# A change to a kernel

A Trainium2 kernel in raw Bass. Each change is traced through the code before it is run; then its result is given, and at the end why.

## The inputs

From the reference program:

~~~python
D_MODEL = 1024
BATCH = 1
SEQ = 256
DEPTH = 2
N_HEADS = 16
HEAD_DIM = D_MODEL // N_HEADS
N_MIXERS = 2
GRID_W = 64
NA_ROWS = 8
NA_COLS = 16
DIL_GROUPS = ((128, 1), (512, 4), (2048, 16))
N_GROUPS = len(DIL_GROUPS)
BAND_BLOCK = 128
D_FF = -(-8 * D_MODEL // (3 * 256)) * 256
RMS_EPS = 1e-6
NEG_INF = -1e30
N_A_LAYERS = (DEPTH + 1) // 2
N_B_LAYERS = DEPTH // 2
MEM_LEN = 256
EPS = 1e-6
N_NORMS = 8
D_FF_2 = 2816
RW_HEADS = 8
RW_HEAD_DIM = 64
RW_WIDTH = RW_HEADS * RW_HEAD_DIM
RW_DECAY_RANK = 64
RW_AAA_RANK = 64
RW_GATE_RANK = 128
RW_LN_EPS = 64e-5
RW_SIZES = (RW_WIDTH, RW_WIDTH, RW_WIDTH, RW_DECAY_RANK, RW_AAA_RANK, RW_GATE_RANK)
RW_IN = 3 * RW_WIDTH + RW_DECAY_RANK + RW_AAA_RANK + RW_GATE_RANK
RT_HEADS = 4
RT_KEY_DIM = 128
RT_VAL_DIM = 128
RT_WIDTH = RT_HEADS * RT_VAL_DIM
RT_CHUNK = 128
RT_ROPE_BASE = 10000.0
RT_SIZES = (RT_HEADS * RT_KEY_DIM, RT_HEADS * RT_KEY_DIM, RT_WIDTH, RT_WIDTH)
RT_IN = 2 * RT_HEADS * RT_KEY_DIM + 2 * RT_WIDTH
def setup_inputs(seed=0):
    out = dict(first_inputs(seed))
    for name, value in second_inputs(seed + 1).items():
        if name != "x":
            out[name + "_2"] = value
    return out
def setup_inputs(seed=0):
    import zlib
    import numpy as np
    out = dict(_drawn_inputs(seed))
    spreads = {}
    factors = {'mem_norm_g_2': 3.376,
     'rw_w2_2': 3.726,
     'rw_a0_2': 3.626,
     'rw_k_k_2': 2.827,
     'rw_ln_g_2': 6.831,
     'rw_ln_b_2': 6.542,
     'rt_gn_g_2': 6.495,
     'rt_gn_b_2': 6.355,
     'dsa_q_norm_g_2': 6.546,
     'dsa_kv_norm_g_2': 8.0,
     'sc_conv_b_2': 55.553}
    for name, (base, spread) in spreads.items():
        noise = np.random.default_rng([zlib.crc32(name.encode()), seed]).standard_normal(out[name].shape)
        drawn = base * np.exp(spread * noise) if base else spread * noise
        out[name] = __import__('jax').numpy.asarray(drawn.astype(out[name].dtype))
    for name, factor in factors.items():
        out[name] = (out[name] * factor).astype(out[name].dtype)
    return out
~~~

## The kernel

This version passes the check below. Parts that the changes do not touch are left out, as marked.

~~~python
from contextlib import ExitStack
import numpy as np
import concourse.bass as bass
from concourse import mybir
P = 128
D = 1024
T = 256
KT = D // P
FF = 2816
FT = FF // P
CHUNK = 2048
HEADS, HD = 16, 64
EPS = 1e-6
F32 = mybir.dt.float32
F32R = mybir.dt.float32r
I32 = mybir.dt.int32
ALU = mybir.AluOpType
ACT = mybir.ActivationFunctionType
AXX = mybir.AxisListType.X
STAGES = (
    ("na", 0), ("ffn", 0), ("dil", 0), ("ffn", 1),
    ("ffn", 2), ("rwrt", 0), ("xa", 0), ("ffn", 3),
    ("ffn", 4), ("dsa", 0), ("xa", 1), ("ffn", 5),
)
VECS = [(f"{s}{i}_{w}", KT) for s, i in STAGES for w in ("pre", "post")] + [
    ("mem_g", 8), ("mu", 14), ("w0", 4), ("a0", 4), ("k_k", 4), ("k_a", 4), ("r_k", 4), ("ln_g", 4), ("ln_b", 4),
    ("gn_g", 4), ("gn_b", 4), ("qn", 2), ("kvn", 1), ("cw0", 4), ("cw1", 4), ("cw2", 4), ("cb", 4),
]
VCOL = {}
NV = 0
for _n, _w in VECS:
    VCOL[_n] = NV
    NV += _w
RT_H = 4
CONSTS = [("ident", 128), ("ones", 128), ("blk", 128), ("swap", 128), ("slopes", 16), ("na_mask", 64),
          ("dist", 1024), ("rot_c", 256), ("rot_s", 256), ("decay", 2048), ("amask", 512), ("levels", 768),
          ("scan", 256), ("causal", 512)]
CCOL = {}
NC_ = 0
# ... lines 40 to 46 stand in the diff
for _n, _w in SMALLS:
    SCOL[_n] = (SMALL_N, _w)
    SMALL_N += _w
def small_parts(w):
    two = lambda a: a.reshape(2, P, 512).transpose(1, 0, 2).reshape(P, 1024)
    return {"wa2": np.concatenate([w["rw_w2_2"][0], w["rw_a2_2"][0]], axis=0), "g2": w["rw_g2_2"][0],
            "uq": two(w["dsa_w_uq_2"][0].reshape(256, 512)), "qi": two(w["dsa_w_qi_2"][0].reshape(256, 512)),
            "uk": w["dsa_w_uk_2"][0].reshape(4, P, P).transpose(1, 0, 2).reshape(P, 512),
            "uv": w["dsa_w_uv_2"][0].transpose(1, 0, 2).reshape(P, 512)}
def proj_chunks(kind):
    return {"na": 12, "ffn": FT, "dil": 36, "rwrt": 15, "xa": 6, "dsa": 9}[kind]
def out_tiles(kind):
    return {"na": 8, "ffn": FT, "dil": 8, "rwrt": 8, "xa": 4, "dsa": 8}[kind]
def n_chunks(stages):
    return sum(proj_chunks(k) + out_tiles(k) // 2 for k, _ in stages)
def build_program(nc, stages, wstream, xin, memin, vecs_d, consts_d, rpb, small, out):
    NCH = n_chunks(stages)
    with ExitStack() as ctx:
        def sb(name, shape, dt=F32):
            return ctx.enter_context(nc.sbuf_tensor(name, shape, dt))
        sems = {}
        def sem(name):
            if name not in sems:
                sems[name] = ctx.enter_context(nc.semaphore(name))
            return sems[name]
        NORM = {"sq": KT, "hi": KT, "lo": KT, "st": 1, "mv": 1, "rs": 1, "bc": 1, "rb": 1}
        attn = lambda units, groups: {**{n: units for n in ("s", "sm", "p", "pn", "pt", "pts", "pv")}, "od": groups}
        ADDS = {"ffn": {n: FT for n in ("th", "a", "m", "hi2", "lo2")}, "na": {**attn(32, 8), "oh": 8},
                "dil": {**attn(32, 8), "oh": 8}, "xa": {**attn(8, 4), "oh": 4}, "dsa": attn(16, 8), "rwrt": {}}
        base, count = {}, {}
        def shares(tag, group, adds):
            for n, by in adds.items():
                base[tag, n] = (f"{group}_{n}", count.get((group, n), 0))
                count[group, n] = base[tag, n][1] + by
        for s_, (kind_, _) in enumerate(stages):
            shares(f"s{s_}pre", "pre", {**NORM, "x": KT if s_ else 0})
            shares(f"s{s_}", "ffn" if kind_ == "ffn" else "attn", ADDS[kind_])
            if kind_ == "xa":
                shares(f"s{s_}m", "mem", {**NORM, "n": KT, "ld": 16})
            shares(f"s{s_}post", "post", {"sq": KT, "st": 1, "mv": 1, "rs": 1, "bc": 1, "rb": 1, "ob": 3})
        shares("end", "pre", {"x": KT})
        def sg(tag, n):
            return sem(base[tag, n][0] if (tag, n) in base else f"{tag}_{n}")
        def at(tag, n, value):
            return sg(tag, n), value + (base[tag, n][1] if (tag, n) in base else 0)
        xT = sb("xT", [P, KT, T])
        xh = sb("xh", [P, KT, T], F32R)
        xl = sb("xl", [P, KT, T], F32R)
        raw = sb("raw", [P, 3, CHUNK])
        whi = sb("whi", [P, 3, CHUNK], F32R)
        wlo = sb("wlo", [P, 3, CHUNK], F32R)
        vecs = sb("vecs", [P, NV])
        cst = sb("cst", [P, 3 * 128 + 16])
        rB = sb("rB", [P, T])
        rP = sb("rP", [P, T])
        rsc = sb("rsc", [P, 4])
        nt = sb("nt", [P, 16])
        power = sb("power", [P, 4])
        sm = sb("sm", [P, 16])
        Sb = sb("Sb", [P, 2, 512])
        PTb = sb("PTb", [P, 2, 512])
        ar_at = -(-nc.sbuf_base // 64) * 64
        AR = nc.alloc_sbuf_tensor_at("AR", [P, 2 * FT, T], F32R, offset=ar_at)
        FS = (nc.sbuf_usable_end - ar_at - 16 * T * 4) // 4 // 16 * 16
        F0 = nc.alloc_sbuf_tensor_at("F0", [P, FS], F32, offset=ar_at + 16 * T * 4)
        ident = cst[:, 0:128]
        ones = cst[:, 128:256]
        blk = cst[:, 256:384]
        slopes = cst[:, 384:400]
        acc = [ctx.enter_context(nc.psum_tensor(f"acc{i}", [P, 512], F32)) for i in range(4)]
        pj = [ctx.enter_context(nc.psum_tensor(f"pj{i}", [P, 512], F32)) for i in range(3)]
        mb = ctx.enter_context(nc.psum_tensor("mb", [P, 512], F32))
        def v(name, k):
            return vecs[:, VCOL[name] + k:VCOL[name] + k + 1]
        def c_dram(name):
            a, n = CCOL[name]
            return consts_d[:, a:a + n]
        def arena():
            at = [0]
            def take(*shape):
                n = int(np.prod(shape))
                a = F0[:, at[0]:at[0] + n]
                at[0] += n
                assert at[0] <= FS, (at[0], FS)
                if len(shape) == 2:
                    a = a.rearrange("p (a b) -> p a b", b=shape[1])
                elif len(shape) == 3:
                    a = a.rearrange("p (a b c) -> p a b c", b=shape[1], c=shape[2])
                elif len(shape) == 4:
                    a = a.rearrange("p (a b c d) -> p a b c d", b=shape[1], c=shape[2], d=shape[3])
                return a
            return take
        w_raw = [sem(f"w_raw{j}") for j in range(3)]
        w_hi = sem("w_hi")
        w_lo = sem("w_lo")
        w_used = sem("w_used")
        pj_free = sem("pj_free")
        x_in = [sem(f"x_in{i}") for i in range(2)]
        vchain = sem("vchain")
        class Walk:
            def __init__(self):
                self.g = 0
                self.p = 0
        def chunk_loop(eng, w, n, body, peel=0, is_proj=False, last=False):
            g0, p0 = w.g, w.p
            for c in range(peel):
                body(c, g0 + c, (g0 + c) % 3, (g0 + c) // 3, p0 + c, (p0 + c) % 3)
            rest = n - peel
            q = max(0, (rest - 3) // 3) if last else rest // 3
            c0 = peel
            if q > 1:
                with eng.Fori(0, q) as i:
                    for j in range(3):
                        s = c0 + j
                        body(i * 3 + s, i * 3 + (g0 + s), (g0 + s) % 3, i + (g0 + s) // 3,
                             i * 3 + (p0 + s), (p0 + s) % 3)
                c0 += 3 * q
            for c in range(c0, n):
                body(c, g0 + c, (g0 + c) % 3, (g0 + c) // 3, p0 + c, (p0 + c) % 3)
            w.g += n
            if is_proj:
                w.p += n
        def mm3(o, slot, b, k_hi, k_lo, first, last, inc=None):
            wh = whi[:, slot, b * P:(b + 1) * P]
            wl = wlo[:, slot, b * P:(b + 1) * P]
            nc.tensor.matmul(o, wh, k_hi, start=first, stop=False, skip_group_check=True)
            nc.tensor.matmul(o, wh, k_lo, start=False, stop=False, skip_group_check=True)
            return nc.tensor.matmul(o, wl, k_hi, start=False, stop=last, skip_group_check=True)
        def mm3t(o, wh, wl, k_hi, k_lo, first, last):
            nc.tensor.matmul(o, k_hi, wh, start=first, stop=False, skip_group_check=True)
            nc.tensor.matmul(o, k_lo, wh, start=False, stop=False, skip_group_check=True)
            return nc.tensor.matmul(o, k_hi, wl, start=False, stop=last, skip_group_check=True)
        after_chunk = []
        mid_tile = []
        split_tag = []
        def tile_fm(bank, half, slot, hs=xh, ls=xl, off=0, lofs=0):
            first_of = split_tag.pop() if split_tag else None
            for k in range(KT):
                if first_of:
                    nc.tensor.wait_ge(*at(first_of, "lo", k + 1))
                last = mm3(bank[:, half * T:(half + 1) * T], slot, half * KT + k, hs[:, off + k, :], ls[:, lofs + k, :],
                           k == 0, k == KT - 1)
                if mid_tile and half == 1 and k == KT // 2:
                    mid_tile.pop()()
            return last
        def pair_tm(bank, slot, hs=xh, ls=xl, off=0, lofs=0):
            for t in range(2):
                tt = slice(t * P, (t + 1) * P)
                for k in range(KT):
# ... lines 196 to 201 stand in the diff
                tt = slice(t * P, (t + 1) * P)
                for k in range(KT):
                    wk = slice((half * KT + k) * P, (half * KT + k) * P + n)
                    last = mm3t(bank[:, half * T + t * P:half * T + t * P + n], whi[:, slot, wk], wlo[:, slot, wk],
                                xh[:, k, tt], xl[:, k, tt], k == 0, k == KT - 1)
            return last
        n_v = [0]
        def link(dve, ins):
            n_v[0] += 1
            ins.then_inc(vchain, 1)
            dve.wait_ge(vchain, n_v[0])
        def rsqrt(dve, y, x, n, tmp, tmi):
            link(dve, nc.vector.tensor_scalar(tmi.bitcast(I32), x.bitcast(I32), 1, None, ALU.logical_shift_right))
            link(dve, nc.vector.tensor_scalar(y.bitcast(I32), tmi.bitcast(I32), -1.0, float(0x5F3759DF),
                                              ALU.mult, ALU.add))
            for _ in range(3):
                link(dve, nc.vector.tensor_tensor(tmp, y, y, ALU.mult))
                link(dve, nc.vector.scalar_tensor_tensor(tmp, tmp, -0.5, x, ALU.mult, ALU.mult))
                link(dve, nc.vector.scalar_tensor_tensor(y, tmp, 1.5, y, ALU.add, ALU.mult))
        def act_hi(act, g, gs, it, c):
            if isinstance(g, int) and g + 3 >= NCH:
                return
            act.wait_ge(w_used, g + 1)
            act.wait_ge(w_raw[gs], (it + 2) * 16)
            nc.scalar.activation(whi[:, gs, :], raw[:, gs, :], ACT.Copy).then_inc(w_hi, 1)
        def dve_lo(dve, g, gs):
            if isinstance(g, int) and g + 3 >= NCH:
                return
            dve.wait_ge(w_hi, g + 4)
            nc.vector.tensor_tensor(wlo[:, gs, :], raw[:, gs, :], whi[:, gs, :].bitcast(F32),
                                    ALU.subtract).then_inc(w_lo, 1)
        def first_lo(dve, j):
            dve.wait_ge(w_hi, j + 1)
            nc.vector.tensor_tensor(wlo[:, j, :], raw[:, j, :], whi[:, j, :].bitcast(F32),
                                    ALU.subtract).then_inc(w_lo, 1)
        def out_dve(dve, w, nk):
            chunk_loop(dve, w, nk // 2 - 1, lambda c, g, gs, it, p, ps: dve_lo(dve, g, gs), peel=1, last=True)
        def act_phase(act, w, n, is_proj=False):
            chunk_loop(act, w, n, lambda c, g, gs, it, p, ps: act_hi(act, g, gs, it, c), is_proj=is_proj)
        SQoff = FS - KT * T
        SQ = F0[:, SQoff:SQoff + KT * T].rearrange("p (k t) -> p k t", t=T)
        def perm_view(a):
            return a.rearrange("p (r l) -> p l r", r=4)
        def natural(a):
            return a.rearrange("p (l r) -> p l r", r=4)
        def stat_pe(pe, tag, k, src):
            pe.wait_ge(*at(tag, "sq", k + 1))
            for t in range(2):
                x = nc.tensor.matmul(mb[:, 510 + t:511 + t], src[:, k, t * P:(t + 1) * P], ones[:, 0:1],
                                     start=k == 0 and t == 0, stop=k == KT - 1, skip_group_check=True)
            if k == KT - 1:
                x.then_inc(sg(tag, "st"), 1)
        def stats_pe(pe, tag, src=None):
            for k in range(KT):
                stat_pe(pe, tag, k, SQ if src is None else src)
        def stats_dve(dve, tag, half=1.0):
            dve.wait_ge(*at(tag, "st", 1))
            nc.vector.tensor_scalar(nt[:, 0:2], mb[:, 510:512], 1.0 / (D * half * half), EPS / (half * half),
                                    ALU.mult, ALU.add).then_inc(sg(tag, "mv"), 1)
        def stats_pool(gp, tag, rs):
            gp.wait_ge(*at(tag, "mv", 1))
            nc.gpsimd.tensor_tensor(rs, nt[:, 0:2], power[:, 0:2], ALU.pow).then_inc(sg(tag, "rs"), 1)
        def bcast_pe(pe, tag, rs):
            pe.wait_ge(*at(tag, "rs", 1))
            for t in range(2):
                last = nc.tensor.matmul(mb[:, t * P:(t + 1) * P], rs[:, t:t + 1].to_broadcast([P, P]), ident,
                                        start=True, stop=True)
            last.then_inc(sg(tag, "bc"), 1)
        def bcast_dve(dve, tag, dst):
            dve.wait_ge(*at(tag, "bc", 1))
            nc.vector.tensor_copy(dst, mb[:, 0:T]).then_inc(sg(tag, "rb"), 1)
            dve.wait_ge(*at(tag, "rb", 1))
        def pre_act(act, tag, gain, perm, tiles=range(KT)):
            for k in tiles:
                if tag != "s0pre":
                    act.wait_ge(*at(tag, "x", k + 1))
                src = xT[:, k, :]
                nc.scalar.activation(SQ[:, k, :] if not perm else perm_view(SQ[:, k, :]),
                                     src if not perm else natural(src), ACT.Square).then_inc(sg(tag, "sq"), 1)
                nc.scalar.activation(xh[:, k, :] if not perm else perm_view(xh[:, k, :]),
# ... lines 282 to 308 left out
        def post_dve(dve, w, tag, gain, half, nxt):
# ... lines 310 to 320 left out
            dve_lo(dve, w.g, w.g % 3)
# ... lines 322 to 364 left out
        def proj_pe(pe, w, n, tiles):
            def body(c, g, gs, it, p, ps):
# ... lines 367 to 370 left out
                if after_chunk:
                    after_chunk.pop(0)()
            chunk_loop(pe, w, n, body, peel=min(n, len(after_chunk)), is_proj=True)
        def pair_pe(pe, w):
            tag = split_tag.pop()
            for c in range(2):
                pe.wait_ge(w_lo, w.g + c + 1)
                pe.wait_ge(pj_free, w.p + c + 1)
            for k in range(KT):
                pe.wait_ge(*at(tag, "lo", k + 1))
                for c in range(2):
                    for half in range(2):
                        last = mm3(pj[(w.p + c) % 3][:, half * T:(half + 1) * T], (w.g + c) % 3, half * KT + k,
                                   xh[:, k, :], xl[:, k, :], k == 0 and half == 0, k == KT - 1)
                    if k == KT - 1:
                        last.then_inc(w_used, 1)
            w.g += 2
            w.p += 2
            after_chunk.pop(0)()
            mid_tile.append(after_chunk.pop(0))
# ... lines 391 to 426 left out
        def attn_dve(dve, tag, units, u0, finish, after=lambda i: None, busy=()):
# ... lines 428 to 454 left out
        def attn_act(act, tag, units, u0, finish, after=lambda i: None):
# ... lines 456 to 497 left out
        def ffn(tag):
# ... lines 499 to 503 left out
            def pe_f(pe, w):
# ... lines 505 to 507 left out
                pair_pe(pe, w)
# ... lines 509 to 511 left out
            def dve_f(dve, w):
                def body(c, g, gs, it, p, ps):
# ... lines 514 to 517 left out
                    if not isinstance(c, int) or c:
                        dve_lo(dve, g, gs)
# ... lines 520 to 527 left out
                                            M, (AR[:, bass.ds(c, 1), :] if not isinstance(c, int)
                                                else AR[:, c, :]).bitcast(F32),
                                            ALU.subtract).then_inc(sg(tag, "lo2"), 1)
                chunk_loop(dve, w, FT, body, peel=2, is_proj=True)
                out_dve(dve, w, FT)
            def act_f(act, w):
                def body(c, g, gs, it, p, ps):
                    if not isinstance(c, int) or c != 1:
                        act_hi(act, g, gs, it, c)
                    if isinstance(c, int) and c == 0:
                        act_hi(act, g + 1, (g + 1) % 3, (g + 1) // 3, c)
                    act.wait_ge(pj_free, p + 4)
                    nc.scalar.activation(TH, GU[:, 0:T], ACT.Tanh, scale=0.5).then_inc(sg(tag, "th"), 1)
                    act.wait_ge(*at(tag, "m", c + 1))
                    nc.scalar.activation(AR[:, bass.ds(c, 1), :] if not isinstance(c, int) else AR[:, c, :],
                                         M, ACT.Copy).then_inc(sg(tag, "hi2"), 1)
                chunk_loop(act, w, FT, body, peel=2, is_proj=True)
                out_act(act, w, FT)
            return pe_f, dve_f, act_f
        def mixer(tag, kind):
            take = arena()
            na = kind == "na"
            ntr = 2 if na else 6
            QBs, KBs, VBs = ([take(ntr, T) for _ in range(2)], [take(ntr, T) for _ in range(2)],
                             [take(ntr, 2, P) for _ in range(2)])
            if na:
                NB = take(4, 2 * 4 * T)
                MK = take(64)
            else:
                DM = take(2, 512)
            one_bank = lambda grp: mb[:, 0:T]
            Mx = lambda n: sem(f"{tag}_{n}")
            hi_f, lo_f = split_out(tag, not na, one_bank)
            NCP = 3 * ntr // 2
            def chunks_behind(u):
                ps_, i = divmod(u, 8)
                return range(NCP * i // 6, NCP * (i + 1) // 6) if ps_ < 3 and i < 6 else range(0)
            def all_units(p0):
                us = [U for ps_ in range(4) for U in units_of(ps_)]
                for ps_ in range(4):
                    us[8 * ps_]["ready"] = p0 + NCP * (ps_ + 1)
                return us
            def units_of(ps_):
                QB, KB, VB = QBs[ps_ % 2], KBs[ps_ % 2], VBs[ps_ % 2]
                out_ = []
                for hl in range(2):
                    for hp_ in range(2):
                        for t in range(2):
                            h = 4 * ps_ + 2 * hl + hp_
                            rows = slice(64 * hp_, 64 * hp_ + 64)
                            grp = 2 * ps_ + hl
                            tt = slice(t * P, (t + 1) * P)
                            if na:
                                sc = [(QB[rows, hl, tt], KB[rows, hl, :], 0, T)]
                                pv = [(VB[:, hl, j, rows], j * P) for j in range(2)]
                                nk = T
                                b0 = (t * 4 + h % 4) * T
                                bias = NB[:, ps_, b0:b0 + T]
                                soft = lambda S, ps, b=bias: nc.vector.scalar_tensor_tensor(
                                    S, ps, HD ** -0.5, b, ALU.mult, ALU.add)
                            else:
                                b = 3 * hl
                                sc = [(QB[rows, b, tt], KB[rows, b, :], 0, T),
                                      (QB[rows, b + 1, tt], KB[rows, b + 1, tt], T, P),
                                      (QB[rows, b + 2, tt], KB[rows, b + 2, tt], T + P, P)]
                                pv = [(VB[:, b, j, rows], j * P) for j in range(2)]
                                pv += [(VB[:, b + 1, t, rows], T), (VB[:, b + 2, t, rows], T + P)]
                                nk = 512
                                soft = lambda S, ps, t=t, h=h: nc.vector.scalar_tensor_tensor(
                                    S, DM[:, t, :], slopes[:, h:h + 1], ps, ALU.mult, ALU.add)
                            o = one_bank(grp)[rows, tt]
                            out_.append(dict(scores=sc, pv=pv, nk=nk, soft=soft, out=o, grp=grp,
                                             end=hp_ == 1 and t == 1))
                return out_
            def pe_f(pe, w):
                def tiles(c, j, bank, slot):
                    if j == 2:
                        return pair_tm(bank, slot)
                    tile_fm(bank, 0, slot)
                    return tile_fm(bank, 1, slot)
# ... lines 608 to 614 stand in the diff
            def bias_pass(dve, ps_):
                dve.wait_ge(Mx("tm"), 16)
                dve.wait_ge(Mx(f"tl{ps_}"), 16)
                b = NB[:, ps_, :].rearrange("p (a c) -> p a c", c=64)
                link(dve, nc.vector.tensor_tensor(b, b, MK[:, None, :].to_broadcast([P, 2 * 4 * 4, 64]), ALU.add))
            def dve_f(dve, w):
                def evac(ps_, c):
                    dve.wait_ge(w_used, w.g + 1)
                    bank, (i, j) = pj[w.p % 3], divmod(c, 3)
                    QB, KB, VB = QBs[ps_ % 2], KBs[ps_ % 2], VBs[ps_ % 2]
                    qs = 1.0 if na else HD ** -0.5
                    def fm(half, d, scale):
                        return nc.vector.scalar_tensor_tensor(d, bank[:, half * T:(half + 1) * T], scale, rP[:, :],
                                                              ALU.mult, ALU.mult)
                    if j < 2:
                        fm(0, QB[:, 2 * i + j, :], qs)
                        x = fm(1, KB[:, 2 * i + j, :], 1.0)
                    else:
                        for t in range(2):
                            x = nc.vector.tensor_scalar(VB[:, 2 * i:2 * i + 2, t, :],
# ... lines 635 to 641 stand in the diff
                    evac(0, c)
                if na:
                    bias_pass(dve, 0)
                else:
                    dve.wait_ge(Mx("tl"), 16)
                    dve.wait_ge(sem("in_slopes"), 16)
                def behind(u):
                    ps_ = u // 8
                    for c in chunks_behind(u):
# ... lines 651 to 657 stand in the diff
                out_dve(dve, w, 8)
            def act_f(act, w):
                act_phase(act, w, NCP, is_proj=True)
                attn_act(act, tag, all_units(0), 0, hi_f,
                         after=lambda u: [act_phase(act, w, 1, is_proj=True) for _ in chunks_behind(u)])
                out_act(act, w, 8)
            def load(sp):
                if na:
                    sp.dma_start(MK, c_dram("na_mask")).then_inc(Mx("tm"), 16)
                    for ps_ in range(4):
                        sp.dma_start(NB[:, ps_, :], rpb[ps_, :, :]).then_inc(Mx(f"tl{ps_}"), 16)
                else:
                    sp.dma_start(DM.rearrange("p a n -> p (a n)"), c_dram("dist")).then_inc(Mx("tl"), 16)
            return pe_f, dve_f, act_f, load
        def xattn(tag, kind):
            XH = 4
            take = arena()
            take(16, T)
            MR = take(KT, T)
            MS = take(KT, T)
            Q = take(XH, T)
            Kb = take(XH, T)
            V = take(2, XH * P)
            rM = take(T)
            hi_f, lo_f = split_out(tag, False)
            rs = nt[:, 12:14]
            mt = tag + "m"
            units = [dict(scores=[(Q[:, h, t * P:(t + 1) * P], Kb[:, h, :], 0, T)],
                          pv=[(V[:, j, h * P:(h + 1) * P], j * P) for j in range(2)], nk=T,
                          soft=lambda S, ps: nc.vector.tensor_scalar(S, ps, P ** -0.5, None, ALU.mult),
                          out=o_bank(h)[:, t * P:(t + 1) * P], grp=h, end=t == 1)
                     for h in range(XH) for t in range(2)]
            def pe_f(pe, w):
                def k_tiles(c, j, bank, slot):
                    tile_fm(bank, 0, slot, AR, AR, 16, 24)
                    return tile_fm(bank, 1, slot, AR, AR, 16, 24)
                def v_tiles(c, j, bank, slot):
                    return pair_tm(bank, slot, AR, AR, off=16, lofs=24)
                pair_pe(pe, w)
                mid_tile.pop()()
                pe.wait_ge(*at(tag + "pre", "rb", 1))
                stats_pe(pe, mt, MS)
                bcast_pe(pe, mt, rs)
                pe.wait_ge(*at(mt, "lo", KT))
                proj_pe(pe, w, 2, k_tiles)
                proj_pe(pe, w, 2, v_tiles)
                pe.wait_ge(pj_free, 3 + w.p)
                attn_pe(pe, tag, units, 0)
                out_pe(pe, w, 4, 8, tag, "od")
            def dve_f(dve, w):
                def fm(dst, scaled):
                    def body(c, g, gs, it, p, ps):
                        dve.wait_ge(w_used, g + 1)
                        src = pj[ps][:, :].rearrange("p (a t) -> p a t", a=2)
                        d = dst[:, 2 * c:2 * c + 2, :]
                        if scaled:
                            x = nc.vector.tensor_tensor(d, src, rP[:, None, :].to_broadcast([P, 2, T]), ALU.mult)
                        else:
                            x = nc.vector.tensor_copy(d, src)
                        x.then_inc(pj_free, 1)
                        if c or not scaled:
                            dve_lo(dve, g, gs)
                    chunk_loop(dve, w, 2, body, is_proj=True)
                fm(Q, True)
                stats_dve(dve, mt)
                bcast_dve(dve, mt, rM)
                for k in range(KT):
                    nc.vector.scalar_tensor_tensor(MR[:, k, :], MR[:, k, :], v("mem_g", k), rM, ALU.mult, ALU.mult)\
                        .then_inc(sg(mt, "n"), 1)
                for k in range(KT):
                    dve.wait_ge(*at(mt, "hi", k + 1))
                    nc.vector.tensor_tensor(AR[:, 24 + k, :], MR[:, k, :], AR[:, 16 + k, :].bitcast(F32),
                                            ALU.subtract).then_inc(sg(mt, "lo"), 1)
                fm(Kb, False)
                def vbody(c, g, gs, it, p, ps):
                    dve.wait_ge(w_used, g + 1)
                    nc.vector.tensor_copy(V[:, :, 2 * c * P:(2 * c + 2) * P],
                                          pj[ps][:, :].rearrange("p (t n) -> p t n", t=2))\
                        .then_inc(pj_free, 1)
                    dve_lo(dve, g, gs)
# ... lines 738 to 754 left out
        def dsa(tag, kind):
# ... lines 756 to 792 left out
            def pe_f(pe, w):
# ... lines 794 to 801 left out
                pair_pe(pe, w)
# ... lines 803 to 858 left out
            def dve_f(dve, w):
                for c in range(9):
# ... lines 861 to 872 left out
                    if c:
                        dve_lo(dve, w.g, w.g % 3)
# ... lines 875 to 975 left out
        def rwrt(tag, kind):
# ... lines 977 to 1038 left out
            def pe_f(pe, w):
                tt = lambda t: slice(t * P, (t + 1) * P)
                pair_pe(pe, w)
# ... lines 1042 to 1203 left out
            def dve_f(dve, w):
# ... lines 1205 to 1209 left out
                for c in range(15):
# ... lines 1211 to 1232 left out
                    if c:
                        dve_lo(dve, w.g, w.g % 3)
# ... lines 1235 to 1465 left out
        from_stage = {"ffn": lambda tag, k: ffn(tag), "na": mixer, "dil": mixer, "xa": xattn, "dsa": dsa, "rwrt": rwrt}
# ... lines 1467 to 1471 left out
        def half_of(kind, idx):
            return 0.5 if kind == "ffn" and idx >= 2 else 1.0
# ... lines 1474 to 1497 left out
        def _(act):
# ... lines 1499 to 1502 left out
            for i in range(2):
                act.wait_ge(x_in[i], 16)
                pre_act(act, "s0pre", f"{plan[0][1]}{plan[0][2]}_pre", plan[0][1] == "dil", range(4 * i, 4 * i + 4))
# ... lines 1506 to 1509 left out
            for s, kind, idx, fns in plan:
                fns[2](act, w)
                post_act(act, w, f"s{s}post")
                if s + 1 < len(plan):
                    nx = plan[s + 1]
                    pre_act(act, f"s{s + 1}pre", f"{nx[1]}{nx[2]}_pre", nx[1] == "dil")
# ... lines 1516 to 1518 left out
        def _(dve):
# ... lines 1520 to 1523 left out
            for i in range(2):
                dve.wait_ge(x_in[i], 16)
                for k in range(4 * i, 4 * i + 4):
                    pre_lo(dve, "s0pre", f"{plan[0][1]}{plan[0][2]}_pre", plan[0][1] == "dil", k)
                first_lo(dve, i)
            first_lo(dve, 2)
            pre_dve(dve, "s0pre", f"{plan[0][1]}{plan[0][2]}_pre", plan[0][1] == "dil", done_lo=True)
            for s, kind, idx, fns in plan:
                fns[1](dve, w)
                if s + 1 < len(plan):
                    nx = plan[s + 1]
                    nxt = (f"s{s + 1}pre", f"{nx[1]}{nx[2]}_pre", nx[1] == "dil")
# ... lines 1536 to 1538 left out
                if s + 1 < len(plan):
                    if nx[1] in PAIRED:
                        dve_lo(dve, w.g, w.g % 3)
                    pre_dve(dve, *nxt, done_lo=True)
        @block.gpsimd
        def _(gp):
# ... lines 1545 to 1547 left out
            for s, kind, idx, fns in plan:
                if kind == "xa":
                    stats_pool(gp, f"s{s}m", nt[:, 12:14])
                if kind == "dsa":
# ... lines 1552 to 1566 left out
def extra_tiles(kind, idx, w):
    if kind == "xa":
        fm = [fm_tile(w[n][idx], h * P) for n in ("xa_wq_2", "xa_wk_2") for h in range(4)]
        return fm + [x for h in (0, 2) for x in tm_tiles(w["xa_wv_2"][idx], h * P, (h + 1) * P)]
    if kind == "rwrt":
# ... lines 1572 to 1593 left out
def stage_tiles(kind, idx, w):
    if kind == "ffn":
        wg, wu, _ = ffn_weights(idx, w)
        return [x for j in range(FT) for x in (fm_tile(wg, j * P), fm_tile(wu, j * P))]
    if kind == "na":
        W = w["na_w_qkv"][0]
        return qkv_tiles(W, [[i * D + hp * P for i in range(3)] for hp in range(8)])
    if kind == "dil":
# ... lines 1602 to 1609 left out
def out_weight(kind, idx, w):
    if kind == "ffn":
        return ffn_weights(idx, w)[2]
    return {"na": w["na_w_o"][0], "dil": w["dil_w_o"][0], "rwrt": w["ev_w_out_2"][0], "dsa": w["od_w_out_2"][0],
            "xa": w["xa_wo_2"][idx if kind == "xa" else 0]}[kind]
def host_arrays(stages, w):
# ... lines 1616 to 1625 left out
    for kind, idx in STAGES:
        if kind == "ffn" and idx < 2:
            a = (w["norm_ffn_pre"][idx], w["norm_ffn_post"][idx])
        elif kind in ("na", "dil"):
            i = 0 if kind == "na" else 1
            a = (w["norm_mix_pre"][i], w["norm_mix_post"][i])
        else:
            l, j = {("ffn", 2): (0, 0), ("rwrt", 0): (0, 2), ("xa", 0): (0, 4), ("ffn", 3): (0, 6),
                    ("ffn", 4): (1, 0), ("dsa", 0): (1, 2), ("xa", 1): (1, 4), ("ffn", 5): (1, 6)}[kind, idx]
            a = (w["norm_g_2"][l, j], w["norm_g_2"][l, j + 1])
        gains[f"{kind}{idx}_pre"], gains[f"{kind}{idx}_post"] = a
    gains.update(mem_g=w["mem_norm_g_2"], mu=w["rw_mu_2"][0], w0=w["rw_w0_2"][0], a0=w["rw_a0_2"][0],
                 k_k=w["rw_k_k_2"][0], k_a=w["rw_k_a_2"][0], r_k=w["rw_r_k_2"][0], ln_g=w["rw_ln_g_2"][0],
                 ln_b=w["rw_ln_b_2"][0], gn_g=w["rt_gn_g_2"][0], gn_b=w["rt_gn_b_2"][0],
                 qn=w["dsa_q_norm_g_2"][0], kvn=w["dsa_kv_norm_g_2"][0], cw0=w["sc_conv_w_2"][0, 0],
                 cw1=w["sc_conv_w_2"][0, 1], cw2=w["sc_conv_w_2"][0, 2], cb=w["sc_conv_b_2"][0])
# ... lines 1642 to 1646 left out
def bias_tables(a):
    padded = np.concatenate([np.zeros(63, np.float32), a, np.zeros(63, np.float32)])
    p, t, h = np.arange(P), np.arange(2), np.arange(4)
    r, c, ps_ = np.arange(4), np.arange(64), np.arange(4)
    row = 2 * t[None, :] + p[:, None] // 64
    at = 63 - (p % 64)[:, None, None, None, None] + (4 * ps_[:, None, None, None, None, None] + h[:, None, None]) * 465 \
# ... lines 1653 to 1713 left out
~~~

## The check

Each version is built for the chip and then run in the instruction-level simulator with its race detector on. The run must end, and the outputs must be finite and agree with the reference within bounds. A version can fail by a data race, a semaphore race, a deadlock, NaN or inf, wrong values, a read of memory that it has not written, or a refusal by the build. The simulator fills memory that was never written with NaN and refuses most reads of bytes that still belong to an earlier tile.

## Change 1, to the kernel above

~~~diff
--- before.py
+++ after.py
@@ -40,7 +40,7 @@
 for _n, _w in CONSTS:
     CCOL[_n] = (NC_, _w)
     NC_ += _w
-PAIRED = ("ffn", "xa", "dsa", "rwrt")
+PAIRED = ("ffn", "dil", "xa", "dsa", "rwrt")
 SMALLS = [("wa2", 512), ("g2", 512), ("uq", 1024), ("qi", 1024), ("uk", 512), ("uv", 512)]
 SCOL = {}
 SMALL_N = 0
@@ -196,6 +196,8 @@
                     wk = slice(k * T, (k + 1) * T)
                     last = mm3t(bank[:, t * T:(t + 1) * T], whi[:, slot, wk], wlo[:, slot, wk],
                                 hs[:, off + k, tt], ls[:, lofs + k, tt], k == 0, k == KT - 1)
+                    if mid_tile and t == 1 and k == KT // 2:
+                        mid_tile.pop()()
             return last
         def few_tm(bank, half, slot, n):
             for t in range(2):
@@ -608,7 +610,11 @@
                 def proj(c, n):
                     proj_pe(pe, w, n, lambda c0, j, bank, slot: tiles(c0, (c + j) % 3, bank, slot))
                 units = all_units(w.p)
-                proj(0, NCP)
+                if na:
+                    proj(0, NCP)
+                else:
+                    pair_pe(pe, w)
+                    proj(2, NCP - 2)
                 attn_pe(pe, tag, units, 0, deep=1, after=lambda u: [proj(c, 1) for c in chunks_behind(u)])
                 pe.wait_ge(*at(tag, "od", 8))
                 out_pe(pe, w, 8, 8, tag, "od")
@@ -635,7 +641,8 @@
                                                         bank[:, t * T:(t + 1) * T].rearrange("p (b n) -> p b n", b=2),
                                                         rsc[:, 2 + t:3 + t], None, ALU.mult)
                     x.then_inc(pj_free, 1)
-                    dve_lo(dve, w.g, w.g % 3)
+                    if na or ps_ or c:
+                        dve_lo(dve, w.g, w.g % 3)
                     w.g += 1
                     w.p += 1
                 for c in range(NCP):
@@ -651,7 +658,7 @@
                         if ps_ and c == 0:
                             dve.wait_ge(*at(tag, "pv", 8 * ps_))
                         evac(ps_ + 1, c)
-                    if na and ps_ < 3 and u % 8 == 5:
+                    if na and ps_ < 3 and u % 8 == 4:
                         bias_pass(dve, ps_ + 1)
                 attn_dve(dve, tag, all_units(0), 0, lo_f(dve), after=behind,
                          busy=[u for u in range(32) if len(chunks_behind(u))])
~~~

### Trace

1. Hunks in order.
 - `PAIRED` gains `"dil"`: for that stage the DVE calls `dve_lo(dve, w.g, w.g % 3)` before `pre_dve`. This touches `wlo`, `w_hi` and `w_lo`.
 - `pair_tm` may pop `mid_tile` at `t == 1`, k = 4. The popped closure is emitted in the middle of a pj bank's group.
 - The mixer's `pe_f`: dil issues `pair_pe`, then `proj(2, NCP - 2)`. This touches pj banks, `w_used`, `split_tag`, `after_chunk` and `mid_tile`.
 - `evac`: dil skips `dve_lo` for pass 0, chunk 0.
 - `bias_pass` for na moves from unit 5 of each pass to unit 4. This touches `NB`, `MK` and `vchain`.

2. The bias move. For na, NCP = 3, and `chunks_behind` gives chunk 0 at i=1, chunk 1 at i=3, chunk 2 at i=5. Does an earlier `bias_pass(ps_ + 1)` touch anything still in use? It writes `NB[:, ps_ + 1, :]`, a separate slice per pass, while units 8*ps_ .. 8*ps_+7 read `NB[:, ps_, b0:b0 + T]`. It waits `tl{ps_+1}` and `tm` itself, and `link` waits for its own completion. Its readers start at unit 8*(ps_+1), later still on the DVE. This closes.

3. The count of `dve_lo` calls in dil. `dve_lo(g)` prepares chunk g+3. The early call uses w.g = g0, the stage's first chunk, and the skipped call in `evac(0, 0)` had the same g0. One replaces the other, so `w_lo` still rises once per chunk. Can the early call block? It waits `w_hi` g0+4; ACT gives that after `w_used` g0+1, which `pair_pe` raises after chunk 0. `pair_pe` needs `lo` to KT, and the main loop then calls `pre_dve` with `done_lo=True`, so those come earlier in the DVE stream. `if na or ps_ or c` keeps the later passes' calls. No cycle appears.

4. Chunk kinds after the pair. Chunks 0 and 1 of dil have j = 0 and 1, feature-major, which is what `pair_pe` computes with `mm3`. `proj(2, 7)` passes `(c + j) % 3` with c = 2, so its first chunk has kind 2 and goes to `pair_tm`. `evac` has `divmod(2, 3)` = (0, 2), token-major. The kinds agree if `j` counts from the call's first chunk; the lines computing it in `proj_pe` are left out, but `proj(c, 1)` for chunks behind attention already relies on that.

5. Where the popped closures go. `pair_pe` ends with `after_chunk.pop(0)()` and `mid_tile.append(after_chunk.pop(0))`. The filling lines are left out. xattn shows the pattern: `pair_pe`, then `mid_tile.pop()()`, then for its own memory the explicit `stats_pe` and `bcast_pe`, and its DVE scales Q by `rP`. So the two closures are taken to be the stage's statistics and its `bcast_pe`, and `after_chunk` is empty afterwards.

6. `proj(2, 7)` through `chunk_loop`. `proj_pe` calls it with `peel=min(n, len(after_chunk))` = min(7, 0) = 0. Then rest = 7 and q = 7 // 3 = 2. `if q > 1` holds, so `with eng.Fori(0, q) as i` is opened at once and three bodies are emitted inside it. Trips: i=0 runs chunks 2, 3, 4; i=1 runs chunks 5, 6, 7; chunk 8 follows outside. Is the pending closure inside the loop? The first body, j=0, is kind 2; `pair_tm` reaches t=1, k=4 with `mid_tile` non-empty and pops it. The pop happens once in Python, but its instructions lie in the Fori body and therefore run on both trips: in chunk 2 and again in chunk 5.

7. The old path for comparison: `proj(0, 9)` had two entries in `after_chunk`, hence peel = 2, and both closures were emitted in straight-line code before the Fori of 2 trips over chunks 2..7. The peel was what kept them out of the loop. The new `mid_tile` has no counterpart in the peel expression.

8. What the second trip does. `pe.wait_ge(*at(tag, "rs", 1))` is already met. The two matmuls rewrite `mb[:, 0:256]` from the same `rs`, and `last.then_inc(sg(tag, "bc"), 1)` fires again. Does this rewrite collide with the DVE's copy in dil itself? Chunk 5 reuses chunk 2's pj bank, so it needs that bank freed through `pj_free`, and `evac` of chunk 2 follows `bcast_dve` on the DVE, which ends with a wait on `rb`. Within dil the rewrite is ordered, and the values are unchanged.

9. The surplus increment. `shares(f"s{s_}pre", "pre", {**NORM, ...})` puts every pre stage's `bc` on one semaphore, `pre_bc`, with 1 counted per stage. Stages 0, 1, 2 should leave 3. After dil (stage 2) it holds 4. Stage 3, ffn 1, has base 3, so `bcast_dve` waits `pre_bc >= 4`, which already holds.

10. Consequence in stage 3. The DVE runs `stats_dve` (waits `st`, increments `mv`); GpSimd computes `rs` after `mv`; the PE waits `rs` and then writes `mb[:, 0:T]`. The DVE, right after issuing its `nt` write, passes the stale `bc` wait and issues `nc.vector.tensor_copy(dst, mb[:, 0:T])`. Nothing orders that read with the PE's broadcast write. The Trainium skill's PSUM page also says two engines on one bank and quadrant at once is an error the hardware does not arbitrate. The copied row would be the contents left by an earlier broadcast, so values would go wrong as well, but they stay finite.

11. Could the PE's chain close this through another wait? The PE's write waits only on `rs`, itself after `mv`; the DVE's copy needs none of `rs`, and no PE wait on `rb` precedes the write. The order is open on every schedule.

12. Weighing. The bias move, the `wlo` bookkeeping and the chunk kinds hold. The deferred broadcast emitted inside a two-trip Fori raises `pre_bc` twice, and the first unordered access is stage 3's `mb` copy against the PE broadcast. Stale scale values are the later symptom of the same fault. The forecast is a data race on the `mb` bank; the remaining doubt is the left-out lines that fill `after_chunk`.

Verdict before the run: it fails with a data race (chance of passing: 14 in 100).

### Result

The version failed with a data race.

~~~text
PsumBankConflict: PSUM bank conflict (core 0): PE WRITE(mb) and the earlier DVE READ(mb) both use PSUM bank 7, partitions 0-31, and nothing orders them: the earlier instruction is DVE instruction #648 and engine PE is only synchronized with DVE instructions through #647.
Prior Instruction I-3714 : DVE TensorCopy wait:S[pre_bc]>=4 out=[dt.float32@rP_set:[[256, 128], [1, 256]]] in=[dt.float32@mb_set:[[512, 128], [1, 256]]]  update:S[pre_rb]++1
Current Instruction I-11106 :  PE Matmult wait:S[pre_rs]>=4 out=[dt.float32@mb_set:[[512, 128], [1, 128]]] in=[dt.float32@cst_set:[[400, 128], [1, 128]], dt.float32@rsc_set+2:[[4, 128], [0, 128]]] start_tensor_calc=True stop_tensor_calc=True tile_size=(128, 128) tile_position=(0, 0) 
~~~

## Trying a fix

Steps 6 to 9 of the trace found it: DVE instruction #648 copies `mb` on `pre_bc` >= 4, stage 3's value, already met by dil's second increment, while the PE write waits only on `pre_rs` >= 4. The repair must emit the pending `mid_tile` closure once, in straight-line code; the peel in `proj_pe` covers every caller.

~~~diff
--- before.py
+++ after.py
@@ -373,5 +373,5 @@
                 if after_chunk:
                     after_chunk.pop(0)()
-            chunk_loop(pe, w, n, body, peel=min(n, len(after_chunk)), is_proj=True)
+            chunk_loop(pe, w, n, body, peel=min(n, max(len(after_chunk), len(mid_tile))), is_proj=True)
         def pair_pe(pe, w):
             tag = split_tag.pop()
~~~

For dil the peel becomes 1: chunk 2 pops the broadcast outside the loop, chunks 3 to 8 fill two trips of the Fori, and `pre_bc` rises once, so stage 3 waits for its own broadcast. Calls with nothing in `mid_tile` keep their peel. The remaining risk is how the left-out lines of `proj_pe` derive the chunk kind after one peeled chunk, or a fault in the later stages that the race hid. Both look less likely than a pass. Chance of passing: 87 in 100.

The patched version passed the check.

The pass confirms that with peel 1 the deferred closure runs once. The patch cures the fault and adds no wait; chunk 2 is now straight-line, and chunk 8, straight-line before, is now in the loop. No printed place needs the same mend. The bias move and the early `dve_lo` passed with the rest but were not tested alone, and the patched version was not run on a chip.

## Why change 1 failed

A closure popped while a `Fori` body is being emitted becomes part of that body and runs once per trip. A semaphore that several stages share by fixed bases then stays too high for each later stage. Before the change, dil kept its closures in `after_chunk`, and the peel counted that list.

A chip would be harmed too: the early copy can take an older broadcast into `rP`, and the PSUM page says a PE write colliding with a VectorE read on one bank and quadrant raises an error and spoils the read.

The trace in hindsight. The forecast was right, and by the real cause. Step 6 decided it, with peel 0, two trips and the pop inside the body; steps 9 and 10 carry the count on to the unordered pair. Recounted, these numbers hold. Step 5 rested on left-out lines and a guess from xattn about what the closures do; the waits in the message and the pass of the patched version bear out that the broadcast was the doubled one. Step 4 also leaned on the unprinted computation of `j`; the patched version supports it in the simulator. The stale values of step 10 were not observed, since the check stopped at the conflict.

To carry over. When a Python callback is deferred into a loop body that may be emitted under a hardware loop, check that it is emitted outside the loop, for example by a peel that covers the iteration that pops it; otherwise its semaphore increments run once per trip and later waits on a shared counter pass early.
